# A change to a kernel

A Trainium2 kernel in raw Bass. Each change is traced through the code before it is run; then its result is given, and at the end why.

## The inputs

From the reference program:

~~~python
D_MODEL = 2048
BATCH = 1
SEQ = 256
DEPTH = 1
CHUNK = 64
HG_HEADS = 8
HG_DK = 128
HG_DV = 128
HG_WIDTH = HG_HEADS * HG_DV
AT_HEADS = 16
AT_DH = 64
AT_WIDTH = AT_HEADS * AT_DH
LEFT_CHUNKS = 8
BAND = (LEFT_CHUNKS + 1) * CHUNK
REL_CLIP = 256
N_REL = 2 * REL_CLIP + 1
D_FF = 4 * D_MODEL
N_BRANCH = 2
EPS = 1e-6
D_IN = 4 * HG_WIDTH + 3 * AT_WIDTH + N_BRANCH * D_MODEL
SPLIT_POINTS = (HG_WIDTH, 2 * HG_WIDTH, 3 * HG_WIDTH, 4 * HG_WIDTH,
                4 * HG_WIDTH + AT_WIDTH, 4 * HG_WIDTH + 2 * AT_WIDTH, 4 * HG_WIDTH + 3 * AT_WIDTH)
GRID_W = 64
GM_GROUPS = 8
GM_HEAD = 128
GM_WIDTH = GM_GROUPS * GM_HEAD
CHUNK_2 = 128
NA_HEADS = 16
NA_HEAD_DIM = 64
NA_WIDTH = NA_HEADS * NA_HEAD_DIM
NA_KR = 8
NA_KC = 16
IN_COLS = 2 * GM_WIDTH + 3 * NA_WIDTH + N_BRANCH * D_MODEL
D_FF_2 = 5504
CONV_W = 3
RMS_EPS = 1e-6
LN_EPS = 1e-5
NEG_INF = -1e30
_drawn_inputs = setup_inputs
def setup_inputs(seed=0):
    out = dict(first_inputs(seed))
    for name, value in second_inputs(seed + 1).items():
        if name != "x":
            out[name + "_2"] = value
    return out
def setup_inputs(seed=0):
    import zlib
    import numpy as np
    out = dict(_drawn_inputs(seed))
    spreads = {}
    factors = {'hg_norm_w': 6.794,
     'rel_bias': 5.947,
     'norm_mix_w': 4.459,
     'gm_ln_b_2': 8.0,
     'conv_b_2': 8.0,
     'norm_mlp_w': 8.0}
    for name, (base, spread) in spreads.items():
        noise = np.random.default_rng([zlib.crc32(name.encode()), seed]).standard_normal(out[name].shape)
        drawn = base * np.exp(spread * noise) if base else spread * noise
        out[name] = __import__('jax').numpy.asarray(drawn.astype(out[name].dtype))
    for name, factor in factors.items():
        out[name] = (out[name] * factor).astype(out[name].dtype)
    return out
~~~

## The kernel

This version passes the check below. Parts that the changes do not touch are left out, as marked.

~~~python
from contextlib import ExitStack
import concourse.bass as bass
import numpy as np
from concourse import mybir
F32 = mybir.dt.float32
F32R = mybir.dt.float32r
BF16 = mybir.dt.bfloat16
ALU = mybir.AluOpType
ACT = mybir.ActivationFunctionType
AX_X = mybir.AxisListType.X
ds = bass.ds
P = 128
T = 256
NT = T // P
# ... lines 15 to 22 left out
AT_SCALE = 64 ** -0.5
# ... lines 24 to 33 left out
KB = 8
# ... lines 35 to 39 left out
    def __init__(self, name, before, iters, blocks, tiles, crosses, shapes=None):
# ... lines 41 to 92 left out
def down_units(step):
    nk = FF2 % KB if step.group < 0 else KB
    return [(u // nk, u % nk, nk) for u in (2 * step.t, 2 * step.t + 1)]
# ... lines 96 to 107 left out
    out, before = {}, None
    for name, iters, blocks, tiles, crosses, shapes in plan:
        before = out[name] = Phase(name, before, iters, blocks, tiles, crosses, shapes)
# ... lines 111 to 121 left out
):
    ph = phases()
    last_phase = ph["ffn2last"]
    with ExitStack() as ctx:
# ... lines 126 to 136 left out
        XY = sb("XY", [P, KD, 2 * T], F32R)
        G = sb("G", [P, 2 * KD, T])
        Gf = G[:, :, :].rearrange("p a t -> p (a t)")
        U = G[:, 0:KD, :]
# ... lines 141 to 147 left out
        HS = sb("HS", [P, 4, 4, P])
# ... lines 149 to 158 left out
        probs = sb("probs", [P, NT, 2, T])
# ... lines 160 to 164 left out
        psE, psA, psT, psS, psX = (psum(n) for n in ("psE", "psA", "psT", "psS", "psX"))
# ... lines 166 to 169 left out
        mix_rs, mix_ln = small[:, 24:27], small[:, 28:31]
        tok_r1, tok_ln, tok_ms, tok_rs = (small[:, 40 + 2 * n:42 + 2 * n] for n in range(4))
        val_sum, val_mean, val_sq, val_rs = small[:, 48:52], small[:, 52:54], small[:, 54:56], small[:, 56:58]
        val_banks = [[acc[0], acc[1]], [psA, psE]]
        gain, shift = Gf[:, 0:WIDTH], Gf[:, WIDTH:2 * WIDTH]
        def head_value(kind, i):
            if i == HEADS - 1:
                return (v_nat, av_nat)[kind][:, :, :]
            return G[:, KD + 2 * i + kind, :].rearrange("p (a n) -> p a n", a=NT)
        def near_value(i):
            if i < 5:
                return G[:, (8, 9, 12, 16, 20)[i], :].rearrange("p (a n) -> p a n", a=NT)
            return (AT[:, 0:NT, :], v_nat[:, :, :], av_nat[:, :, :])[i - 5]
        def head2_bank(i, t):
            return acc[(7 * i + t) % 2]
        def values(a):
            return Gf[:, 24 * T + a * WIDTH:24 * T + (a + 1) * WIDTH]
        def wk(n):
            return work[:, n, 0:T]
        KQ = HS[:, 0, :, :].rearrange("p a t -> p (a t)")
        GT = HS[:, 1, :, :].rearrange("p a t -> p (a t)")
        def spans(n):
# ... lines 192 to 197 stand in the diff
            return x[:, T - 1:P - 1:-1]
        four_banks = [acc[0], acc[1], psT, psX]
        def ffn_bank(p, i, t):
            if p.name.startswith("ffn2"):
                return up_banks[(p.tile(i, t) - ph["ffn2first"].tbase) % 3]
            shift = -ffn_counts(p.name)[1] % 4 if p.name.endswith("first") else 0
            return four_banks[(t + shift) % 4]
        up_banks = [acc[0], acc[1], acc_first]
        down_banks = [[psT, psX], [psE, psA]]
        final_row = Gf[:, NT * D:(NT + 1) * D]
        final_last = Gf[:, (NT + 1) * D:(NT + 1) * D + NT * CHUNK]
        square_sums = small[:, 48:56]
        def token_part(a, c):
            return Gf[:, a * D + c * CHUNK:a * D + (c + 1) * CHUNK]
        def on_last_chunk(name, step):
            return name == "ffn2last" and down_units(step)[0][0] == LAST_CHUNK
        def complete(step):
            return step.kind == "up" and step.half == 1
        def gate_of(i, b):
            j, half = divmod(b, 2)
            return i * 16 + (4 * (j // 2) + 2 * half + j % 2)
        def mixed_before(b, blocks):
# ... lines 220 to 229 left out
        dve_step, act_step = sem("dve_step"), sem("act_step")
# ... lines 231 to 238 left out
        def S(name):
            if name not in names:
                names[name] = sem(name)
            return names[name]
# ... lines 243 to 245 left out
        def _(sp):
# ... lines 247 to 293 left out
            for a in range(NT):
                for c, (c0, c1) in enumerate(((0, OUT_ACT), (D - CHUNK, D))):
# ... lines 296 to 300 left out
        def _(pe):
            def products(p, i, b, bank, X, k0, first, last, nk=KB, col=0, width=P, operand=None, ks=None, used=1):
                s = p.slot(i, b)
                hi = w_hi[s][:, 0:nk * width].rearrange("p (k n) -> p k n", k=nk)
                lo = w_lo[s][:, 0:nk * width].rearrange("p (k n) -> p k n", k=nk)
                ks = range(nk) if ks is None else ks
                if col == 0 and ks[0] == 0:
                    pe.wait_ge(lo_ready, p.block(i, b) - RAW + 1)
                def high(k):
                    return nc.tensor.matmul(bank[:, :], hi[:, k, col:col + P], X[:, k0 + k, :],
                                            start=first and k == 0, stop=last and k == nk - 1 and k % 2 == 1,
                                            skip_group_check=True)
                def low(k):
                    return nc.tensor.matmul(bank[:, 0:T], lo[:, k, col:col + P], X[:, k0 + k, 0:T],
                                            start=False, stop=last and k == nk - 1 and k % 2 == 0, skip_group_check=True)
                for k in ks:
                    if operand is not None:
                        pe.wait_ge(*operand(k0 + k))
                    if k % 2 == 0:
                        high(k)
                        done = low(k)
                    else:
                        low(k)
                        done = high(k)
                if col + P == width and used:
                    done.then_inc(w_used, used)
            def value_products(p, b, X, banks, ready, turn=False):
# ... lines 328 to 332 left out
                for k in range(2):
# ... lines 334 to 336 left out
                    for a in range(NT):
# ... lines 338 to 343 left out
                        done = nc.tensor.matmul(bank[:, :], x_lo, hi[:, k, :], start=False, stop=last, skip_group_check=True)
                done.then_inc(w_used, 1)
            def raw_products(b, banks):
                pe.wait_ge(landed[b], 16)
                for k in range(2):
                    pe.wait_ge(u_ready, 2 * b + k + 1)
                    for a in range(NT):
                        done = nc.tensor.matmul(banks[a][:, :], U[:, 2 * b + k, a * P:(a + 1) * P],
                                                w_raw[b][:, k * CHUNK:(k + 1) * CHUNK],
                                                start=b + k == 0, stop=False, skip_group_check=True)
                done.then_inc(w_used, 1)
            def token_sums(n, col):
                for a in range(NT):
                    done = nc.tensor.matmul(psT[:, col + a:col + a + 1], sqacc[:, n, a * P:(a + 1) * P], ones[:, 0:1],
                                            start=True, stop=True)
                return done
# ... lines 360 to 363 left out
            def rms_sum(source=0, dst=psS):
# ... lines 365 to 392 left out
            def level_products(n):
                def job(i):
                    pe.wait_ge(S("kq_ready"), (LEVELS + 1) * i + n + 1)
                    if n >= 2:
                        pe.wait_ge(S("pairs_taken"), LEVELS * i + n - 1)
                    z, nb, bank = 1 << n, P >> (n + 1), pair_bank(n)
                    done = nc.tensor.matmul(bank[:, 0:P], HS[:, 3, 0, :], hs_view(P, [[2 * z, nb], [P + z, 2], [1, z]]), start=True, stop=True)
                    if n == 0:
                        for a in range(NT):
                            done = nc.tensor.matmul(bank[:, (a + 1) * P:(a + 2) * P], HS[:, 0, 3 * a, :], HS[:, 2, a, :],
                                                    start=True, stop=True)
                    done.then_inc(S("pairs_full"), 1)
                return job
            def tile_pairs(i):
                pe.wait_ge(S("kq_ready"), (LEVELS + 1) * i + LEVELS + 1)
                nc.tensor.matmul(psE[:, T:T + P], HS[:, 0, 0, :], HS[:, 0, 1, :], start=True, stop=True).then_inc(S("top_full"), 1)
            def scan_out(i):
                pe.wait_ge(S("pairs_taken"), LEVELS * (i + 1))
                pe.wait_ge(S("top_copied"), i + 1)
                v = head_value(0, i)
                nc.tensor.matmul(psE[:, 0:T], v[:, 0, :], AT[:, 0:2, :], start=True, stop=False, skip_group_check=True)
                nc.tensor.matmul(psE[:, P:T], v[:, 1, :], AT[:, 2, :], start=False, stop=True,
                                 skip_group_check=True).then_inc(S("o_full"), 1)
# ... lines 416 to 432 stand in the diff
                parts = [(0, 0), (0, 1), (1, 1)] if x == 1 else [(0, 0), (0, 1), (1, 0), (1, 1)]
                def job(i):
                    pe.wait_ge(S(f"probs_ready{x}"), i * 2 + 2)
                    for h, bank in enumerate((psT, psX)):
                        for n, (k, q) in enumerate(parts):
                            done = nc.tensor.transpose(bank[:, n * P:(n + 1) * P], probs[:, q, h, k * P:(k + 1) * P], ident[:, :])
                        done.then_inc(S(f"pT_full{x}"), 1)
                return job
            def attend(x):
                def job(i):
                    pe.wait_ge(S(f"pT_ready{x}"), i * 3 + 3)
                    av = head_value(1, i) if x == 1 else near_value(i)
                    for h in range(2):
                        nc.tensor.matmul(psS[64 * h:64 * h + 64, 0:T], av[:, 0, 64 * h:64 * h + 64],
                                         pT[:, 0:2, :] if h == 0 else wk(6), start=True, stop=False, skip_group_check=True)
                    for h in range(2):
                        dst = psS[64 * h:64 * h + 64, :]
                        if x == 1:
                            done = nc.tensor.matmul(dst[:, P:T], av[:, 1, 64 * h:64 * h + 64],
                                                    pT[:, 2, :] if h == 0 else wk(7)[:, 0:P],
                                                    start=False, stop=True, skip_group_check=True)
                        else:
                            done = nc.tensor.matmul(dst[:, 0:T], av[:, 1, 64 * h:64 * h + 64],
                                                    pT[:, 2:4, :] if h == 0 else wk(7),
                                                    start=False, stop=True, skip_group_check=True)
                    done.then_inc(S(f"attended{x}"), 1)
                return job
            after1 = {
                5: [level_products(0)],
                6: [level_products(1)],
                7: [level_products(2)],
# ... lines 464 to 471 stand in the diff
            for i in range(p.iters):
                in_tiles(p, i, XU, after1, lambda t: acc_first if t == 0 else acc[(t - 1) % 2])
            def branches(name):
                p = ph[name]
                X = XY if name == "branch1" else XU
                x = name[-1]
                for i in range(p.iters):
                    for b in range(p.blocks):
                        pe.wait_ge(acc_free, p.tile(i, b) - 3 + TILE_CREDIT)
                        if b < 2:
                            pe.wait_ge(acc_free, p.tbase - 1 + b + TILE_CREDIT)
                        if i + b == 0:
                            pe.wait_ge(S(f"ya_ready{x}"), HEADS - 1)
                            products(p, i, b, four_banks[0], X, 0, True, True, ks=range(KB - 1), used=0)
                        elif i == 0 and b == 1:
                            pe.wait_ge(S(f"yb_ready{x}"), HEADS)
                            products(p, i, b, four_banks[1], X, KB, True, True, used=0)
                            pe.wait_ge(S(f"ya_ready{x}"), HEADS)
                            products(p, i, 0, four_banks[0], X, 0, True, True, ks=(KB - 1,), used=2)
                        else:
                            products(p, i, b, four_banks[b % 4], X, KB * (b % 2), True, True)
            def out_projection(name):
# ... lines 494 to 507 left out
            def ffn(name, i, X, A, ready, operand=None, sums=0):
                p, tile, waited = ph[name], 0, set()
                for b, s in enumerate(FFN[name]):
# ... lines 511 to 520 left out
                    nk = FF2 % KB if s.group < 0 else KB
                    if s.group not in waited:
                        pe.wait_ge(ready, made(name, i, s.group) + nk)
                        waited.add(s.group)
# ... lines 525 to 531 left out
            def token_downs(p, i, b, s, A, halves, used):
# ... lines 533 to 536 left out
                for e, (c, k, nk) in enumerate(down_units(s)):
# ... lines 538 to 540 left out
                    for a in halves:
# ... lines 542 to 549 left out
                        done = nc.tensor.matmul(bank[:, :], x_lo, hi[:, e, :], start=False, stop=k == nk - 1, skip_group_check=True)
                if used:
                    done.then_inc(w_used, used)
                return done
# ... lines 554 to 559 left out
            for b in range(p.blocks):
                c = b // (KD // 2)
                if b in (KD, 3 * KD // 2):
                    pe.wait_ge(S("gv_ready"), NT * (c - 1))
                value_products(p, b, XY, val_banks[c % 2], one_by_one(x_ready, KD))
                if b == 3:
                    pe.wait_ge(sq_added, 2 * KD)
                    rms_sum()
                    pe.wait_ge(sq2_added, KD)
                    token_sums(0, 0)
                    token_sums(1, 2).then_inc(S("tok_sum"), 1)
                    rms_sum(1, psX)
            pe.wait_ge(S("ws_in"), 16)
            def mix(i):
                if i % 2:
                    return
                pe.wait_ge(S("vn_ready"), NT)
                pe.wait_ge(S("ya_z2"), i)
                for n in range(2 * NT):
                    h, a = i + n // NT, n % NT
                    done = nc.tensor.matmul(psA[:, n * P:(n + 1) * P], values(a)[:, h * P:(h + 1) * P],
                                            HS[:, 0:2, :, :].rearrange("p a b c -> p (a b c)")[:, ds(h * P, P)],
                                            start=True, stop=True)
# ... lines 583 to 590 stand in the diff
            p = ph["heads2"]
            for i in range(p.iters):
                in_tiles(p, i, XY, after2, lambda t: head2_bank(i, t))
            branches("branch2")
            out_projection("out2")
            ffn("ffn2first", 0, XU, XY, S("act2_ready"), operand=one_by_one(x_ready, 2 * KD), sums=3 * KD)
            for i in range(ph["ffn2"].iters):
                ffn("ffn2", i, XU, XY, S("act2_ready"))
            ffn("ffn2last", 0, XU, XY, S("act2_ready"))
            last = [(b, s) for b, s in enumerate(FFN["ffn2last"]) if on_last_chunk("ffn2last", s)]
            for b, s in last:
                done = token_downs(last_phase, 0, b, s, XY, (0,), 0)
            done.then_inc(S("first_half"), 1)
            for b, s in last:
                token_downs(last_phase, 0, b, s, XY, (1,), 1)
        @block.scalar
        def _(act):
            link = Link(act, act_step)
            act.dma_start(cols[:, :], columns).then_inc(v_in, 16)
            act.dma_start(ident[:, :], identity).then_inc(c_in, 16)
            act.preload_act_table_set("natural_log_exp_and_others")
            def round_block(p, i, b):
# ... lines 613 to 623 left out
            def rstd(dst, src, width, eps, tmp, done):
                link(act.activation(tmp, src, ACT.Ln, bias=eps, scale=1.0 / width))
                act.activation(dst, tmp, ACT.Exp, scale=-0.5).then_inc(done, 1)
            act.wait_ge(S("eps_set"), 4)
            for q in range(KD // 2):
                act.wait_ge(x_in[q], 16)
                act.activation(squares[:, 2 * q:2 * q + 2, :], hT[:, 2 * q:2 * q + 2, :], ACT.Square).then_inc(S("squared"), 1)
                if q % 2:
                    four = slice(2 * q - 2, 2 * q + 2)
# ... lines 633 to 638 left out
            def value_tile(c, a):
# ... lines 640 to 642 left out
                near = 4 if c < 2 else 3
                ins = act.activation(G[:, KD + 2 * h0 + kind:KD + 2 * (h0 + near - 1) + kind + 1:2, a * P:(a + 1) * P],
                                     bank[:, 0:near, :], ACT.Copy, scale=scale)
                if near == 3:
                    ins = act.activation((v_nat, av_nat)[kind][:, a, :], bank[:, 3, :], ACT.Copy, scale=scale)
                ins.then_inc(S("vals_out"), 1)
            for b in range(p.blocks):
                if b:
                    round_block(p, 0, b)
                if 4 <= b < KB:
                    four = slice(4 * b - 2 * KB, 4 * b - 2 * KB + 4)
# ... lines 654 to 660 left out
                if b == 10:
# ... lines 662 to 664 left out
                    rstd(rs[:, :], psS[:, 0:T], D, eps_rms, rs1[:, :], rs_ready)
# ... lines 666 to 690 left out
            def softmax_exp(a, nk, x, i):
                act.wait_ge(S(f"max_ready{x}"), i * 2 + a + 1)
                for h in range(2):
                    ins = act.activation(probs[:, a, h, 0:nk], probs[:, a, h, 0:nk], ACT.Exp,
                                         bias=soft[:, 1, a, h:h + 1], accum_out=soft[:, 2, a, h:h + 1])
                    ins.then_inc(S(f"exp_done{x}"), 1)
            def evac_pT(h, x, i):
# ... lines 698 to 700 left out
                    act.activation(pT[:, 0:n, :], psT[:, 0:n * P], ACT.Copy).then_inc(S(f"pT_ready{x}"), 1)
                else:
                    act.activation(wk(6), psX[:, 0:T], ACT.Copy).then_inc(S(f"pT_ready{x}"), 1)
                    act.activation(wk(7)[:, 0:(n - 2) * P], psX[:, T:n * P], ACT.Copy).then_inc(S(f"pT_ready{x}"), 1)
            def high_of_attention(x, i, X):
                act.wait_ge(S(f"attended{x}"), i + 1)
                act.activation(X[:, ds(i + HEADS, 1), 0:T], psS[:, 0:T].rearrange("p (a t) -> p a t", a=1),
                               ACT.Copy).then_inc(S(f"ybh_ready{x}"), 1)
            for i in range(p.iters):
                for b in range(p.blocks):
                    t = b // 2
                    if b == 0:
                        round_next(p, i, b)
                    if b % 2:
                        copy_cross(p, i, t, b, acc_first if t == 0 else acc[(t - 1) % 2])
                        round_next(p, i, b)
                    if b == 1:
                        sigmoid_of(0, "hf_z", "hf_sig", i)
                    if b and b % 2 == 0 and b not in (14, 16):
                        round_next(p, i, b)
                    if b == 3:
                        sigmoid_of(2, "hq_z", "hq_sig", i)
# ... lines 723 to 731 stand in the diff
                        act.activation(AT[:, 1, :], psE[:, T:T + P], ACT.Copy).then_inc(S("top_copied"), 1)
                        round_next(p, i, b)
                    if b == 16:
                        act.wait_ge(S("o_full"), i + 1)
                        act.activation(wk(0)[:, 0:P], psE[:, 0:P], ACT.Copy)
                        act.activation(wk(0)[:, P:T], turned(psE), ACT.Copy).then_inc(S("o_copied"), 1)
                        evac_pT(0, 1, i)
                        evac_pT(1, 1, i)
                        round_next(p, i, b)
                        if i == HEADS - 1:
                            act.preload_act_table_set("natural_log_exp_and_others")
                    if b == 17:
                        high_of_attention(1, i, XY)
                        act.wait_ge(S("o_sum"), i + 1)
                        link(act.activation(wk(5), psE[:, 0:T], ACT.Ln, bias=eps_rms, scale=1.0 / P))
                        act.activation(wk(5), wk(5), ACT.Exp, scale=-0.5).then_inc(S("o_rstd"), 1)
                        act.wait_ge(S("ya_z1"), i + 1)
                        act.activation(XY[:, ds(i, 1), 0:T], work[:, 0:1, 0:T], ACT.Copy).then_inc(S("yah_ready1"), 1)
            def free_cross(p, i, t):
                act.wait_ge(acc_free, p.tile(i, t) - 1 + TILE_CREDIT)
            def branches(name, X):
                p, x = ph[name], name[-1]
# ... lines 754 to 782 left out
            rstd(rs[:, :], psS[:, 0:T], D, eps_rms, rs1[:, :], rs_ready)
# ... lines 784 to 789 left out
            def ffn1(name, i):
                p, tile, c = ph[name], 0, 0
                for b, s in enumerate(FFN[name]):
# ... lines 793 to 808 left out
            def norms_one():
                act.wait_ge(stat_done, 3)
                link(act.activation(rs[:, :], psS[:, 0:T], ACT.Ln, bias=eps_rms, scale=1.0 / D))
# ... lines 812 to 822 left out
            def value_squares():
                act.wait_ge(S("tok_mean"), 3)
                for a in range(NT):
                    if a:
                        act.wait_ge(S("val_squared"), a)
                    act.activation(probs[:, :, :, :].rearrange("p a b c -> p (a b c)"), values(a), ACT.Square, bias=val_mean[:, a:a + 1],
# ... lines 829 to 846 left out
                    for a in range(NT):
                        for h in range(4):
                            ins = act.activation(near_value(4 * (c - 2) + h)[:, a, :], val_banks[c % 2][a][:, h * P:(h + 1) * P],
                                                 ACT.Copy, scale=tok_rs[:, a:a + 1])
                        ins.then_inc(S("av_out"), 1)
                if b in (7, 15):
                    act.wait_ge(S("tok_mean"), 2)
                    act.wait_ge(w_used, p.block(0, b) + 1)
                    for a in range(NT):
                        act.activation(values(a)[:, c * CHUNK:(c + 1) * CHUNK], val_banks[c][a][:, :], ACT.Gelu_apprx_tanh,
                                       scale=tok_rs[:, a:a + 1], accum_out=val_sum[:, 2 * c + a:2 * c + a + 1]).then_inc(S("gv_ready"), 1)
            p = ph["heads2"]
            round_block(p, 0, 0)
            for i in range(p.iters):
                for b in range(p.blocks):
                    t = b // 2
                    if b % 2:
                        copy_cross(p, i, t, b, head2_bank(i, t))
                    round_next(p, i, b)
                    if b == 1:
                        act.wait_ge(S("u_z"), i + 1)
                        act.activation(wk(0), wk(0), ACT.Gelu_apprx_tanh).then_inc(S("u_ready"), 1)
# ... lines 869 to 877 stand in the diff
                    if b == 12:
                        evac_pT(1, 2, i)
                    if b == 13:
                        high_of_attention(2, i, XU)
            branches("branch2", XY)
            out_projection("out2", XU, 2, C_FFN2)
            act.wait_ge(stat_done, 5)
            rstd(rs[:, :], psS[:, 0:T], D, eps_rms, rs1[:, :], rs_ready)
            def final_squares(c, halves):
                g = chunk_number("ffn2last", 0, FF2 // KB - 1, c)
                for a in halves:
                    act.wait_ge(S("chunk_out"), NT * g + a + 1)
                    if NT * c + a >= 2:
                        act.wait_ge(S("sqf_added"), NT * c + a - 1)
                    act.activation(probs[:, a, :, :].rearrange("p b c -> p (b c)"), token_part(a, c), ACT.Square,
                                   accum_out=square_sums[:, 4 * a + c:4 * a + c + 1]).then_inc(S("sqf_added"), 1)
            def conv_late(u, n):
                if u is None:
                    return
                if u.value == 0:
                    act.wait_ge(S("gate_conv"), n + 1)
                    act.activation(wk(4), wk(2), ACT.Silu).then_inc(S("gate_silu"), 1)
# ... lines 900 to 902 left out
            def ffn2(name, i, late):
                p, tile, c = ph[name], 0, 0
                for b, s in enumerate(FFN[name]):
# ... lines 906 to 941 left out
        def _(pool):
            def add_square(n):
                pool.wait_ge(sq_ready, n + 1)
                nc.gpsimd.tensor_tensor(sqacc[:, 0, :], sqacc[:, 0, :], sqb[:, 0, :], ALU.add).then_inc(sq_added, 1)
# ... lines 946 to 964 left out
            for b in range(p.blocks):
                add_square(KD + b)
                pool.wait_ge(sq2_ready, b + 1)
                nc.gpsimd.tensor_tensor(sqacc[:, 1, :], sqacc[:, 1, :], sqb[:, 1, :], ALU.add).then_inc(sq2_added, 1)
# ... lines 969 to 973 left out
        def _(dve):
# ... lines 975 to 987 left out
            def tile_sum(p, i, c, b, t, bank, dst):
                dve.wait_ge(cross_ready, p.cross(i, c) + 1)
                mark(V.tensor_tensor(dst, bank[:, 0:T], cross[:, p.cross(i, c) % 2, :], ALU.add), acc_free,
# ... lines 991 to 994 left out
            for n, (dst, value) in enumerate(((eps_rms, RMS_EPS), (eps_ln, LN_EPS), (small[:, 3:4], 0.0), (small[:, 4:5], 0.0))):
# ... lines 996 to 1000 left out
            def first_low_operands(n):
                four = slice(4 * n, 4 * n + 4)
# ... lines 1003 to 1012 left out
            def squares_sum(n):
                if n == KD // 2:
                    dve.wait_ge(S("squared"), KD // 2)
                if n > 1:
                    link(V.tensor_tensor(squares[:, 0:n, :], squares[:, 0:n, :], squares[:, n:2 * n, :], ALU.add))
                else:
                    mark(V.tensor_tensor(sqacc[:, 0, :], squares[:, 0, :], squares[:, 1, :], ALU.add), S("sq_first"), 1)
# ... lines 1020 to 1024 left out
            def lower_bounds():
                dve.wait_ge(S("lb_exp"), 1)
                link(V.tensor_tensor(lbt[:, 16:24], lbt[:, 0:8], lbt[:, 8:16], ALU.add))
# ... lines 1028 to 1040 left out
            def forget_gate(i):
                dve.wait_ge(S("hf_sig"), i + 1)
                for a, sig in enumerate((wk(4)[:, 0:P], turned(wk(4)))):
                    link(V.tensor_scalar(HS[:, 1, a, :], sig, omlb[:, ds(i, 1)], lbc[:, ds(i, 1)], ALU.mult, ALU.add))
                link(V.tensor_scalar(HS[:, 0, 0:4:3, :], HS[:, 1, 0:NT, :], -1.0, 1.0, ALU.mult, ALU.add))
            def widen_spans(n, i):
                z, nb = 1 << n, P >> n
                both = [[T + z, 2], [2 * z, nb], [1, z]]
                dve.wait_ge(S("pairs_full"), LEVELS * i + n + 1)
                ins = V.tensor_tensor(hs_view(0, both), hs_view(0, both),
                                      hs_view(spans(n).offset - KQ.offset + 1, [[-1, 2], [2, nb], [0, z]]), ALU.mult)
                if n < LEVELS - 1:
                    link(ins)
                    ins = gather_keys(n + 1)
                mark(ins, S("kq_ready"), (LEVELS + 1) * i + n + 2)
            def next_spans(n):
                old = spans(n).rearrange("p (b h) -> p h b", h=2)
                link(V.tensor_tensor(spans(n + 1), old[:, 0, :], old[:, 1, :], ALU.mult))
            def take_pairs(n, i):
                bank, both = pair_bank(n), AT[:, 0:3:2, :]
                if n == 0:
                    eye = masks[:, 0:1, :].bitcast(mybir.dt.uint16).to_broadcast([P, NT, P])
                    link(V.copy_predicated(both, eye, bank[:, P:3 * P].rearrange("p (a t) -> p a t", a=NT)))
                source = bank[:, 0:P].rearrange("p (a t) -> p a t", a=1).to_broadcast([P, NT, P])
# ... lines 1065 to 1075 stand in the diff
                dve.wait_ge(S(f"exp_done{x}"), i * 4 + 2 * a + 2)
                link(V.reciprocal(soft[:, 3, a, :], soft[:, 2, a, :]))
                link(V.tensor_scalar(probs[:, a, 0, 0:nk], probs[:, a, 0, 0:nk], soft[:, 3, a, 0:1], None, ALU.mult))
                mark(V.tensor_scalar(probs[:, a, 1, 0:nk], probs[:, a, 1, 0:nk], soft[:, 3, a, 1:2], None, ALU.mult),
                     S(f"probs_ready{x}"), i * 2 + a + 1)
            def low_of_attention(x, i, X):
                dve.wait_ge(S(f"ybh_ready{x}"), i + 1)
                mark(V.tensor_tensor(X[:, ds(i + HEADS, 1), T:2 * T], psS[:, 0:T].rearrange("p (a t) -> p a t", a=1),
                                     X[:, ds(i + HEADS, 1), 0:T].bitcast(F32), ALU.subtract), S(f"yb_ready{x}"), i + 1)
            p = ph["vals1"]
            for b in range(p.blocks):
                low_part(p, 0, b)
                if b == 0:
                    first_low_operands(3)
                if b in (3, 4, 5, 6):
                    squares_sum(KD >> (b - 2))
                if b == 8:
                    bounds_front()
                if b == 12:
                    lower_bounds()
            link(V.memset(AT[:, :, :], 0.0))
            dve.wait_ge(S("masks_set"), 1)
            p = ph["heads1"]
            for i in range(p.iters):
                for b in range(p.blocks):
# ... lines 1101 to 1111 left out
                    if b == 1:
                        if i == 0:
                            dve.wait_ge(rs_ready, 1)
                        scaled_tile(p, i, 0, b, 0, bank, wk(0), S("hf_z"), i + 1)
                    if b == 2:
                        forget_gate(i)
                    if b == 3:
                        scaled_tile(p, i, 1, b, 1, bank, wk(2), S("hq_z"), i + 1)
                    if b == 4:
                        gate_query(i)
                    if b == 5:
                        scaled_tile(p, i, 2, b, 2, bank, wk(3), S("hg_z"), i + 1)
                    if b == 6:
                        dve.wait_ge(S("hg_sig"), i + 1)
                        if i == 0:
                            dve.wait_ge(S("hgw_in"), 16)
                        link(V.scalar_tensor_tensor(wk(3), wk(3), hgw, wk(4), ALU.mult, ALU.mult))
                    if b == 8:
                        dve.wait_ge(S("bias1_in"), 16 * i + 16)
                        link(V.memset(bias[0:64, :, P:P + 64], MASKED))
                    if b == 7:
                        scaled_tile(p, i, 3, b, 3, bank, wk(7), S("k_z"), i + 1)
# ... lines 1134 to 1144 stand in the diff
                        tile_sum(p, i, 5 + n, b, 5 + n, bank, wk(8))
                        ins = V.tensor_tensor(G[:, ds(i * 4 + n, 1), :], work[:, 8:9, 0:T],
                                              rs[:, :].rearrange("p (a t) -> p a t", a=1), ALU.mult)
                        if n == 3:
# ... lines 1149 to 1156 stand in the diff
                    if b == 17:
                        low_of_attention(1, i, XY)
                        dve.wait_ge(S("o_rstd"), i + 1)
                        link(V.tensor_tensor(wk(0), wk(0), wk(5), ALU.mult))
                        mark(V.tensor_tensor(wk(0), wk(0), wk(3), ALU.mult), S("ya_z1"), i + 1)
                        dve.wait_ge(S("yah_ready1"), i + 1)
                        mark(V.tensor_tensor(XY[:, ds(i, 1), T:2 * T], work[:, 0:1, 0:T],
                                             XY[:, ds(i, 1), 0:T].bitcast(F32), ALU.subtract), S("ya_ready1"), i + 1)
            def branches(name, X):
                p, x = ph[name], name[-1]
                for i in range(p.iters):
                    for b in range(p.blocks):
                        low_part(p, i, b)
                        j, half = divmod(b, 2)
                        at = 2 * (j % 2)
                        z = work[:, at + half:at + half + 1, 0:T]
                        tile_sum(p, i, b, b, b, four_banks[b % 4], wk(at + half))
                        gate = G[:, ds(gate_of(i, b), 1), :]
                        dve.wait_ge(S(f"gates_ready{x}"), i * 16 + b + 1)
                        link(V.tensor_tensor(z, z, gate, ALU.mult))
                        if half:
                            mark(V.tensor_tensor(wk(at), wk(at), wk(at + 1), ALU.add), S(f"mz_ready{x}"), i * 8 + j + 1)
# ... lines 1179 to 1183 left out
            def add_to_residual(p, i, b, t, bank, j):
                dve.wait_ge(w_used, p.block(i, b) + 1)
                h = hT[:, ds(j, 1), :]
                link(V.tensor_tensor(h, bank[:, 0:T].rearrange("p (a t) -> p a t", a=1), h, ALU.add))
                mark(V.tensor_tensor(h, bank[:, T:2 * T].rearrange("p (a t) -> p a t", a=1), h, ALU.add), acc_free,
# ... lines 1189 to 1206 left out
            def ffn1(name, i):
                p, tile, c = ph[name], 0, 0
                for b, s in enumerate(FFN[name]):
                    low_part(p, i, b)
                    bank = ffn_bank(p, i, tile)
                    if s.kind == "up" and s.half:
                        tile_sum(p, i, c, b, tile, bank, wk(0))
                        link(V.tensor_tensor(wk(0), wk(0), rs[:, :], ALU.mult))
                        n, at = made(name, i, s.group) + s.t, ring_half(s.group, s.t)
                        mark(V.scalar_tensor_tensor(wk(1), wk(0), 0.0, wk(0), ALU.max, ALU.mult), S("act1_z"), n + 1)
                        dve.wait_ge(S("act1_hi"), n + 1)
                        mark(V.tensor_tensor(XU[:, at, T:2 * T], wk(1), XU[:, at, 0:T].bitcast(F32), ALU.subtract),
# ... lines 1219 to 1230 left out
            def norms_one():
                dve.wait_ge(S("rs1_ready"), 1)
                dve.wait_ge(stat_done, 4)
                link(V.tensor_tensor(wk(8), psX[:, 0:T], rs1[:, :], ALU.mult))
# ... lines 1235 to 1243 left out
            def value_mean():
                dve.wait_ge(S("gv_ready"), 2 * NT)
                link(V.tensor_tensor(val_mean, val_sum[:, 0:2], val_sum[:, 2:4], ALU.add))
                mark(V.tensor_scalar(val_mean, val_mean, -1.0 / WIDTH, None, ALU.mult), S("tok_mean"), 3)
            def centre_values(a):
                dve.wait_ge(S("val_squared"), NT)
                dve.wait_ge(S("bs_in"), 48)
                link(V.scalar_tensor_tensor(values(a), values(a), val_mean[:, a:a + 1], gain, ALU.add, ALU.mult))
            def scale_values(a):
                dve.wait_ge(S("val_squared"), NT + 1)
                mark(V.scalar_tensor_tensor(values(a), values(a), val_rs[:, a:a + 1], shift, ALU.mult, ALU.add), S("vn_ready"), a + 1)
# ... lines 1255 to 1271 left out
            for i in range(p.iters):
                for b in range(p.blocks):
                    low_part(p, i, b)
                    t = b // 2
                    bank = head2_bank(i, t)
                    if b == 1:
                        scaled_tile(p, i, 0, b, 0, bank, wk(0), S("u_z"), i + 1)
                    if b == 3:
                        scaled_tile(p, i, 1, b, 1, bank, wk(7), S("k_z2"), i + 1)
                    if b == 5:
                        scaled_tile(p, i, 2, b, 2, bank, wk(6), S("qk_ready2"), i + 1)
                    if b == 6:
                        dve.wait_ge(S("mix_full"), i // 2 + 1)
                        bs = HS[:, 2:4, :, :].rearrange("p a b c -> p (a b) c")[:, ds(i, 1), :].to_broadcast([P, NT, P])
                        link(V.tensor_tensor(wk(1).rearrange("p (a t) -> p a t", a=NT), psA[:, i % 2 * T:(i % 2 + 1) * T].rearrange("p (a t) -> p a t", a=NT),
                                             bs, ALU.add))
                        dve.wait_ge(S("u_ready"), i + 1)
                        mark(V.tensor_tensor(wk(1), wk(1), wk(0), ALU.mult), S("ya_z2"), i + 1)
                        dve.wait_ge(S("yah_ready2"), i + 1)
                        mark(V.tensor_tensor(XU[:, ds(i, 1), T:2 * T], work[:, 1:2, 0:T],
                                             XU[:, ds(i, 1), 0:T].bitcast(F32), ALU.subtract), S("ya_ready2"), i + 1)
                        dve.wait_ge(S("bias2_in"), 64 * i + 64)
                        for h in range(2):
                            part = bias[:, h, :].rearrange("p (j k) -> p j k", k=64)
# ... lines 1296 to 1302 stand in the diff
                        tile_sum(p, i, 3 + n, b, 3 + n, bank, wk(8))
                        ins = V.tensor_tensor(G[:, ds(i * 4 + n, 1), :], work[:, 8:9, 0:T],
                                              rs[:, :].rearrange("p (a t) -> p a t", a=1), ALU.mult)
                        if n == 3:
# ... lines 1307 to 1315 stand in the diff
            branches("branch2", XY)
            out_projection("out2", XU, 2, C_FFN2)
            dve.wait_ge(S("conv_in"), 16)
            for val in range(2):
                for edge in (0, T + 1):
                    link(V.memset(work[:, val, edge:edge + 1], 0.0))
            dve.wait_ge(rs_ready, 4)
            def low_product(n, at):
                dve.wait_ge(S("act2_hi"), n + 1)
                mark(V.tensor_tensor(XY[:, at, T:2 * T], wk(5), XY[:, at, 0:T].bitcast(F32), ALU.subtract),
                     S("act2_ready"), n + 1)
            def ffn2(name, i, late):
                p, tile, c = ph[name], 0, 0
                for b, s in enumerate(FFN[name]):
                    low_part(p, i, b)
                    if late is not None:
                        low_product(*late)
                        late = None
                    if b and complete(FFN[name][b - 1]):
                        u = FFN[name][b - 1]
                        z, y = work[:, u.value, 1:T + 1], wk(2 + u.value)
                        n, at = made(name, i, u.group) + u.t, ring_half(u.group, u.t)
                        ch = n + u.value * FF2
                        dve.wait_ge(S("conv_first"), n * 2 + u.value + 1)
                        link(V.scalar_tensor_tensor(y, z, convc[:, 1, ds(ch, 1)], y, ALU.mult, ALU.add))
                        ins = V.scalar_tensor_tensor(y, work[:, u.value, 2:T + 2], convc[:, 2, ds(ch, 1)], y, ALU.mult, ALU.add)
                        if u.value == 0:
                            mark(ins, S("gate_conv"), n + 1)
                        else:
# ... lines 1345 to 1347 left out
                            late = (n, at)
# ... lines 1349 to 1354 left out
                    if s.kind == "down":
                        for chunk, k, nk in down_units(s):
                            if k == nk - 1 and not on_last_chunk(name, s):
# ... lines 1358 to 1364 left out
            def chunk_out(p, i, group, c, halves):
                g = chunk_number(p.name, i, group, c)
                for a in halves:
                    bank, h = down_banks[g % 2][a][:, :], token_part(a, c)
                    mark(V.tensor_copy(h, bank) if group < 0 else V.tensor_tensor(h, bank, h, ALU.add), S("chunk_out"), NT * g + a + 1)
# ... lines 1370 to 1379 left out
            for a in range(NT):
# ... lines 1381 to 1387 left out
                mark(V.tensor_reduce(tok_r1[:, a:a + 1], square_sums[:, 4 * a:4 * a + 4], AX_X, ALU.add), S("out_sum"), a + 1)
# ... lines 1389 to 1391 left out
def weight_block(a, name, i, b):
# ... lines 1393 to 1425 left out
    return np.concatenate([part(a["w_down_2"][0], first + k * P, 1, c * CHUNK, CHUNK) for c, k, nk in down_units(step)], axis=1)
# ... lines 1427 to 1470 left out
~~~

## The check

Each version is built for the chip and then run in the instruction-level simulator with its race detector on. The run must end, and the outputs must be finite and agree with the reference within bounds. A version can fail by a data race, a semaphore race, a deadlock, NaN or inf, wrong values, a read of memory that it has not written, or a refusal by the build. The simulator fills memory that was never written with NaN and refuses most reads of bytes that still belong to an earlier tile. The race detector takes semaphore waits and drains, with what follows from them, as order. Queue order serves between TensorE's matmuls and transposes, except in the row-tile case below; on another engine it does not order a compute instruction's write after an earlier compute instruction's read, whatever the distance. It also counts as data races, when nothing orders them, two engines on one PSUM bank and 32-partition quadrant, reads included; two matmuls from different row tiles of one tiling mode into one bank and quadrant; and two Pool instructions in which different Q7 cores both read or both write the same 16 partitions, the cores being counted from each operand's start partition. A wait on an engine's compute instruction covers its earlier compute instructions. Most reads of SBUF or PSUM bytes last written under another tensor's name are refused, padding included.

## Change 1, to the kernel above

~~~diff
--- before.py
+++ after.py
@@ -192,6 +192,9 @@
             return GT[:, 2 * T - (2 * T >> n):2 * T - (T >> n)]
         def hs_view(offset, dims):
             return bass.AP(tensor=KQ.tensor, offset=KQ.offset + offset, ap=[KQ.ap[0], *dims])
+        def score_columns(a, x):
+            near = P if x == 1 else T
+            return slice(a * near, a * near + (T if a else near))
         def pair_bank(n):
             return psE if n % 2 else psA
         def turned(x):
@@ -416,17 +419,15 @@
             def scan_rms(i):
                 pe.wait_ge(S("o_sq"), i + 1)
                 nc.tensor.matmul(psE[:, 0:T], ones[:, :], wk(4), start=True, stop=True).then_inc(S("o_sum"), 1)
-            def scores(a, nk, x):
+            def scores(x):
                 def job(i):
-                    if a == 0:
-                        pe.wait_ge(S(f"qk_ready{x}"), i + 1)
-                        pe.wait_ge(S(f"yb_ready{x}"), i)
-                    else:
-                        pe.wait_ge(S(f"scores_read{x}"), i * 2 + 1)
-                    for h, bank in enumerate((psS, psX)):
-                        q0 = 64 * h
-                        done = nc.tensor.matmul(bank[:, 0:nk], wk(6)[q0:q0 + 64, a * P:(a + 1) * P],
-                                                wk(7)[q0:q0 + 64, 0:nk], start=True, stop=True)
+                    pe.wait_ge(S(f"qk_ready{x}"), i + 1)
+                    pe.wait_ge(S(f"yb_ready{x}"), i)
+                    for a in range(NT):
+                        for h, bank in enumerate((psS, psX)):
+                            q0, at = 64 * h, score_columns(a, x)
+                            done = nc.tensor.matmul(bank[:, at], wk(6)[q0:q0 + 64, a * P:(a + 1) * P],
+                                                    wk(7)[q0:q0 + 64, 0:at.stop - at.start], start=True, stop=True)
                     done.then_inc(S(f"scores_full{x}"), 1)
                 return job
             def prob_transposes(x):
@@ -464,8 +465,9 @@
                 8: [level_products(3)],
                 9: [level_products(4)],
                 10: [level_products(5)],
-                11: [level_products(6), scores(0, P, 1)],
-                13: [tile_pairs, scores(1, T, 1)],
+                11: [level_products(6)],
+                12: [scores(1)],
+                13: [tile_pairs],
                 16: [scan_out, prob_transposes(1)],
                 17: [attend(1), scan_rms],
             }
@@ -583,8 +585,7 @@
                 done.then_inc(S("mix_full"), 1)
             after2 = {
                 5: [mix],
-                6: [scores(0, T, 2)],
-                8: [scores(1, T, 2)],
+                6: [scores(2)],
                 11: [prob_transposes(2)],
                 13: [attend(2)],
             }
@@ -723,9 +724,8 @@
                     if b == 5:
                         act.wait_ge(S("q_ready"), i + 1)
                         sigmoid_of(3, "hg_z", "hg_sig", i)
-                    if b == 11:
+                    if b == 13:
                         softmax_exp(0, P, 1, i)
-                    if b == 13:
                         softmax_exp(1, T, 1, i)
                     if b == 14:
                         act.wait_ge(S("top_full"), i + 1)
@@ -869,9 +869,8 @@
                     if b == 6:
                         act.wait_ge(S("ya_z2"), i + 1)
                         act.activation(XU[:, ds(i, 1), 0:T], work[:, 1:2, 0:T], ACT.Copy).then_inc(S("yah_ready2"), 1)
-                    if b == 7:
+                    if b == 8:
                         softmax_exp(0, T, 2, i)
-                    if b == 9:
                         softmax_exp(1, T, 2, i)
                     if b == 11:
                         evac_pT(0, 2, i)
@@ -1065,11 +1064,11 @@
                 mark(V.copy_predicated(both, masks[:, 1 + 2 * n:3 + 2 * n, :].bitcast(mybir.dt.uint16), source),
                      S("pairs_taken"), LEVELS * i + n + 1)
             def softmax_front(a, nk, x, i):
-                dve.wait_ge(S(f"scores_full{x}"), i * 2 + a + 1)
+                dve.wait_ge(S(f"scores_full{x}"), i + 1)
                 for h, bank in enumerate((psS, psX)):
                     c1 = P * a + T - 1
                     rel = bias[:, h, c1:(c1 - nk if c1 >= nk else None):-1]
-                    link(V.scalar_tensor_tensor(probs[:, a, h, 0:nk], bank[:, 0:nk], AT_SCALE, rel, ALU.mult, ALU.add))
+                    link(V.scalar_tensor_tensor(probs[:, a, h, 0:nk], bank[:, score_columns(a, x)], AT_SCALE, rel, ALU.mult, ALU.add))
                 mark(V.reduce_max(soft[:, 0, a, :], probs[:, a, :, 0:nk], AX_X), S(f"scores_read{x}"), i * 2 + a + 1)
                 mark(V.tensor_scalar(soft[:, 1, a, :], soft[:, 0, a, :], -1.0, None, ALU.mult), S(f"max_ready{x}"), i * 2 + a + 1)
             def softmax_back(a, nk, x, i):
@@ -1134,11 +1133,11 @@
                     if b == 9:
                         scaled_tile(p, i, 4, b, 4, bank, wk(6), S("qk_ready1"), i + 1)
                     if b == 14:
+                        softmax_back(0, P, 1, i)
                         softmax_back(1, T, 1, i)
                         low_part(p, i, b)
-                    if b == 11:
+                    if b == 12:
                         softmax_front(0, P, 1, i)
-                    if b == 13:
                         softmax_front(1, T, 1, i)
                     if b in (11, 13, 15, 17):
                         n = (b - 11) // 2
@@ -1149,8 +1148,6 @@
                             mark(ins, S("gates_z1"), i + 1)
                         else:
                             link(ins)
-                    if b == 12:
-                        softmax_back(0, P, 1, i)
                     if b == 16:
                         dve.wait_ge(S("o_copied"), i + 1)
                         mark(V.tensor_tensor(wk(4), wk(0), wk(0), ALU.mult), S("o_sq"), i + 1)
@@ -1296,7 +1293,6 @@
                             link(V.tensor_tensor(part, part, kTop[:, 0:64].rearrange("p (a k) -> p a k", a=1).to_broadcast([P, 6, 64]), ALU.add))
                     if b == 7:
                         softmax_front(0, T, 2, i)
-                    if b == 9:
                         softmax_front(1, T, 2, i)
                     if b in (7, 9, 11, 13):
                         n = (b - 7) // 2
@@ -1307,9 +1303,8 @@
                             mark(ins, S("gates_z2"), i + 1)
                         else:
                             link(ins)
-                    if b == 8:
+                    if b == 9:
                         softmax_back(0, T, 2, i)
-                    if b == 10:
                         softmax_back(1, T, 2, i)
                     if b == 13:
                         low_of_attention(2, i, XU)
~~~

### Trace

1. The hunks, in order.
- `score_columns(a, x)`: new column slices of psS and psX.
- PE `scores(x)`: both query tiles in one job, four matmuls, one `scores_full{x}` increment per head. The `scores_read{x}` wait is removed.
- `after1`: `scores(1)` at block 12, `tile_pairs` alone at 13.
- `after2`: `scores(2)` at block 6 only.
- ACT heads1: both `softmax_exp` at b == 13. ACT heads2: both at b == 8.
- DVE `softmax_front`: waits `scores_full >= i + 1` and reads `score_columns`.
- DVE heads1: fronts at b == 12, backs at b == 14. DVE heads2: fronts at b == 7, backs at b == 9.

2. Columns. For x = 1, near = 128: a = 0 gives 0:128 and a = 1 gives 128:384. For x = 2, near = 256: 0:256 and 256:512. The widths equal the `nk` passed to `softmax_front` (P, T; T, T), and the moving slice `0:at.stop - at.start` of wk(7) is at most T wide. `psX[:, T:n * P]` with four parts reaches column 512. psS is made by the same `psum(n)` call, whose shape is left out. Each output lies inside one bank of 512 fp32.

3. Written-bits. The a = 1 matmul with `start=True` clears the bits of the bank. The Trainium skill, "PSUM — Partial Sum Buffer", states that this clears bits, not data. Each scores matmul is a whole group, so the a = 0 columns survive. `attend` reopens psS with `start=True` on each half before accumulating, so values hold.

4. Row tiles. Issue order: psS (rows 0-63), psX (rows 64-127), psS (0-63), psX (64-127). Each bank receives only one row tile from this job.
- Earlier full-row writes to psS and psX precede an evacuation: `yb_ready >= i` follows `attended`, which follows `pT_ready >= 3(i-1) + 3`.
- Does `attend` (output partitions 0-63 and 64-127, contraction over 128 rows) meet the scores unordered? It waits `pT_ready`, which follows `pT_full`, `probs_ready`, `exp_done`, `max_ready` and `scores_full`. That chain orders them.

5. Counts. `scores_full` rises once per head: the waits are 1, 1 for i = 0, 4, 4 for i = 3, and 8, 8 for i = 7, matching eight jobs. The increment sits on the last matmul, which covers the earlier three. `max_ready` marks stay `2i + a + 1` (1, 2; 7, 8; 15, 16). `exp_done` rises by two per `softmax_exp`, and the waits are 4i + 2 and 4i + 4. `probs_ready` reaches 2i + 2 for the transposes. `scores_read` is still marked but PE no longer waits for it; its value ends at 16.

6. The removed `scores_read` wait ordered the a = 1 write after DVE's a = 0 read. Both DVE reads now follow all four matmuls.
- Next PE write to psX: `prob_transposes`, behind `probs_ready >= 2i + 2`, a DVE mark later than both fronts.
- Next head's scores: behind `yb_ready >= i`, marked on DVE's last psS read in `low_of_attention`. ACT's psS read comes before that through `ybh_ready`, and ACT's psX reads are earlier ACT instructions covered by the same wait.
- Did the removed wait also guard `tile_pairs`? It stood after `tile_pairs` in the list. It preceded `scan_out`, which has its own `pairs_taken` and `top_copied` waits.

7. wk(6) and wk(7). PE reads them in scores and ACT overwrites them in `evac_pT(1)`. The waits inside `evac_pT` are left out (698-700). `pT_full` is incremented by later PE instructions, and ACT's `max_ready` wait itself follows `scores_full`. So ACT is ordered after the scores by b == 13 (heads1) and b == 8 (heads2).

8. Deadlock, heads1. Lines 1101-1111 (DVE's `low_part` and level jobs) and `in_tiles` are left out. PE's scores come after block 12 and DVE waits for them at its b == 12.
- PE block 12 needs `lo_ready >= block - RAW + 1`, produced by `low_part`. Has DVE issued it before the front? The new front takes the b == 12 place after the left-out lines, the same position relative to them that `softmax_front` held at 11 against scores after block 11. Only b == 14 defers `low_part`, per `low_part(p, i, b)` inside that branch.
- Tile 6 (blocks 12, 13) needs `acc_free` from tile 4 or earlier in its bank `acc[1]`, summed at b == 9. The `tile_sum` at b == 11 precedes b == 12 too.
- `qk_ready1` is marked at b == 9 and `yb_ready` in the previous head. `level_products(6)` after block 11 needs `kq_ready` from DVE steps that had to precede the old scores as well.
- ACT at b == 13 waits `max_ready` 2i + 1 and 2i + 2, both marked at DVE b == 12, after its `copy_cross` and `round_next`. DVE at b == 14 waits `exp_done` from ACT b == 13, and 4i + 4 was already awaited there.
No cycle forms in the printed lines.

9. Deadlock, heads2. PE's scores follow block 6 and need `qk_ready2` (DVE b == 5). DVE waits at b == 7, after `low_part(7)`.
- ACT b == 7: `copy_cross` for tile 3 and `round_next`, with no softmax wait now. DVE's `tile_sum` at b == 7 waits only on that cross.
- ACT b == 8: `round_next`, then `max_ready`, marked by DVE at b == 7 before the tile sum.
- DVE b == 9: `low_part(9)` needs ACT's rounding, issued at b == 8 before the exps. `tile_sum` needs ACT's b == 9 `copy_cross`, which follows the exps and PE block 9. The backs then find `exp_done` = 4i + 4.
Every wait is met by an earlier step.

10. The bias. Both fronts read `bias`.
- heads1: the memset is at b == 8 with `link`, ahead of b == 12.
- heads2: the additions are at b == 6. The a = 1 read spans columns 383 down to 128, and a = 0 spans 255 to 0, both after the linked additions. For x = 1: a = 0 reads 255 to 128, a = 1 reads 383 to 128, unchanged.
- The reload of `bias` is issued in left-out SP lines. Does it wait for the reads? The marks `gates_z{x}` come after the fronts, which now sit earlier than the old a = 1 front. If the reload used `scores_read` or `max_ready`, their counts are unchanged.

11. DVE neighbours. Front 1 follows the `max_ready` mark of front 0 and writes `probs[:, 1]` and `soft[:, 0:2, 1]`, disjoint from the a = 0 bytes ACT is using. `mark` and `link` are left out; `mark` is already followed by a dependent read inside `softmax_front`. Back 1 writes `soft[:, 3, 1]` and `probs[:, 1]` after `exp_done >= 4i + 4`.
- Front writes to `probs` for head i + 1 against the transposes of head i: `scores_full` comes from later PE instructions.
- ACT's write of `soft[:, 2]` against the previous head's reciprocal: ordered through `max_ready`.
- DVE's rewrite of `soft[:, 1]` against ACT's earlier bias read: ordered by the previous `exp_done` wait.
- During the fronts ACT touches only SBUF and the acc banks, so psS and psX have one engine.

12. Weighing. No fault follows from the printed lines. The riskiest new access is the second `start=True` matmul into psS and psX beside unread a = 0 scores. It is closed by the disjoint `score_columns` and by `dve.wait_ge(S(f"scores_full{x}"), i + 1)`. The remaining doubt lies in the unseen lines 1101-1111 and in a possible group check, since `skip_group_check` is absent; `mix` likewise packs closed groups into psA without it. A pass is forecast.

Verdict before the run: it passes the check (chance of passing: 82 in 100).

### Result

The version passed the check. It also gave the right result on a Trainium2 chip.

## Why change 1 passed

A near version failed with a data race:

~~~text
PsumBankConflict: PSUM bank conflict (core 0): DVE READ(psS) and the earlier PE WRITE(psS) both use PSUM bank 6, partitions 0-31, and nothing orders them: the earlier instruction is PE instruction #576 and engine DVE is only synchronized with PE instructions through #575.
Prior Instruction I-2797 :  PE Matmult out=[dt.float32@psS_set+128:[[512, 128], [1, 256]]] in=[dt.float32@work_set+1806:[[2322, 64], [1, 256]], dt.float32@work_set+1676:[[2322, 64], [1, 128]]] start_tensor_calc=True stop_tensor_calc=True tile_size=(64, 128) tile_position=(0, 0) 
[cut]
~~~

From that version to this one:

~~~diff
--- before.py
+++ after.py
@@ -429,5 +429,5 @@
                             done = nc.tensor.matmul(bank[:, at], wk(6)[q0:q0 + 64, a * P:(a + 1) * P],
                                                     wk(7)[q0:q0 + 64, 0:at.stop - at.start], start=True, stop=True)
-                        done.then_inc(S(f"scores_full{x}"), 1)
+                    done.then_inc(S(f"scores_full{x}"), 1)
                 return job
             def prob_transposes(x):
@@ -1065,5 +1065,5 @@
                      S("pairs_taken"), LEVELS * i + n + 1)
             def softmax_front(a, nk, x, i):
-                dve.wait_ge(S(f"scores_full{x}"), i * 2 + a + 1)
+                dve.wait_ge(S(f"scores_full{x}"), i + 1)
                 for h, bank in enumerate((psS, psX)):
                     c1 = P * a + T - 1
~~~

The change puts both query tiles' scores into one bank: in psS, a = 0 goes to columns 0:128 and a = 1 to 128:384 for x = 1 (0:256 and 256:512 for x = 2). The columns are disjoint, but the rule goes by bank and quadrant. The Trainium skill, "PSUM — Partial Sum Buffer", states that two engines on one bank and 32-partition quadrant collide even at different addresses, and the message applies that rule.

The near version incremented `scores_full{x}` inside `for a in range(NT)`, and DVE waited for `i * 2 + a + 1`. The a = 0 front was released after two matmuls, while the third wrote psS. The message shows that write: `psS_set+128` with 256 columns is the a = 1, h = 0 matmul of x = 1, PE #576, and DVE was synchronized only through #575. The message is cut before it prints the read, but a wait met by #575, the second matmul, is the a = 0 front's; the a = 1 front waited for the fourth. Before the change, the removed `scores_read{x}` wait kept this pair apart.

This version attaches `done.then_inc(S(f"scores_full{x}"), 1)` to the fourth matmul only, and both fronts wait `i + 1`. Matmuls complete in program order, so all four writes precede any read. The next PE writes to these banks come behind `probs_ready`, marked after both fronts.

The trace in hindsight. Steps 5 and 6 decided it: one increment on the last matmul, awaited by both fronts, replaces the removed `scores_read` wait. The trace named its riskiest access mainly as a matter of overwritten scores; step 12 credits "the disjoint `score_columns`" together with the wait, yet only the wait, met by the single increment on the fourth matmul, closes the bank conflict, since the near version's reported write used the same columns and failed. Steps 2 (psS shape), 7 (`evac_pT` waits), 8 (DVE level jobs, `in_tiles`), 10 (the `bias` reload) and 11 (`mark`, `link`) rested on left-out lines. The result settles them, and the doubt over a group check: the build accepted the kernel, the run ended without a race, and the chip gave the right result.

To carry over. When a change packs two matmul outputs into different columns of one PSUM bank and drops the wait between them, check that the reader's wait is met only by an increment that covers the last matmul into that bank. Disjoint columns do not keep TensorE and a reading engine apart within a bank and quadrant.
